# A change to a kernel

A Trainium2 kernel in Tile. Each change is traced through the code before it is run; then its result is given, and at the end why.

## The inputs

From the reference program:

~~~python
D_MODEL = 1024
BATCH = 1
SEQ = 512
DEPTH = 1
CHUNK = 64
Q_BLOCK = 128
EPS = 1e-6
D_FF = 2816
N_MOD = 9
GDN_HEADS = 4
GDN_DK = 128
GDN_DV = 128
CONV_K = 4
MLA_HEADS = 4
MLA_NOPE = 128
MLA_ROPE = 64
MLA_V = 128
MLA_Q_LORA = 384
MLA_KV_LORA = 256
ROPE_BASE = 10000.0
GDN_WIDTH = GDN_HEADS * GDN_DV
MLA_WIDTH = MLA_HEADS * MLA_V
MIX_WIDTH = GDN_WIDTH + MLA_WIDTH
IN_SPLITS = (GDN_HEADS * GDN_DK,
             GDN_HEADS * GDN_DK,
             GDN_WIDTH,
             GDN_WIDTH,
             GDN_HEADS,
             GDN_HEADS,
             MLA_Q_LORA,
             MLA_KV_LORA,
             MLA_ROPE)
N_IN = sum(IN_SPLITS)
IN_OFFSETS = tuple(int(o) for o in np.cumsum(IN_SPLITS)[:-1])
kernel_name = "hybrid_gdn_mla_macaron_adaln_block"
~~~

The reference program's inputs, by name, type and shape:

~~~text
x: float32 [1, 512, 1024]
c: float32 [1, 1024]
positions: int32 [1, 512]
w_ada: float32 [1, 1024, 9216]
b_ada: float32 [1, 9216]
ffn1_w_in: float32 [1, 1024, 5632]
ffn1_w_out: float32 [1, 2816, 1024]
w_in: float32 [1, 1024, 2760]
gdn_conv_w: float32 [1, 4, 1536]
gdn_a_log: float32 [1, 4]
gdn_dt_bias: float32 [1, 4]
gdn_norm_w: float32 [1, 128]
mla_q_norm_w: float32 [1, 384]
mla_w_uq: float32 [1, 384, 768]
mla_kv_norm_w: float32 [1, 256]
mla_w_ukv: float32 [1, 256, 1024]
qkn_q_nope: float32 [1, 128]
qkn_q_rope: float32 [1, 64]
qkn_k_nope: float32 [1, 128]
qkn_k_rope: float32 [1, 64]
mla_out_norm_w: float32 [1, 128]
w_out: float32 [1, 1024, 1024]
ffn2_w_in: float32 [1, 1024, 5632]
ffn2_w_out: float32 [1, 2816, 1024]
~~~

## The kernel

This version passes the check below. Parts that the changes do not touch are left out, as marked.

~~~python
import math
from contextlib import contextmanager
import numpy as np
import concourse.bass as bass
import concourse.tile as tile
from concourse import mybir
from concourse.masks import make_identity
from concourse._compat import with_exitstack
F32 = mybir.dt.float32
F32R = mybir.dt.float32r
I32 = mybir.dt.int32
AF = mybir.ActivationFunctionType
ALU = mybir.AluOpType
AX = mybir.AxisListType
P = 128
NT = 512
D = 1024
KT = D // P
# ... lines 19 to 22 left out
HALF = NT // 2
# ... lines 24 to 26 left out
SUMMED = (5, 7)
STEPS = {0: "up0", 1: "up1", 3: "s2", 4: "s3", 6: "s1", 9: "s4", 12: "gate1"}
def drain(*gens):
    gens = list(gens)
    while gens:
        for g in list(gens):
            if next(g, "end") == "end":
# ... lines 34 to 41 left out
class Side:
# ... lines 43 to 46 left out
    def step(self, n=1):
        for _ in range(n):
            while len(self.open) < self.wide and self.todo:
                self.open.append(self.todo.pop(0))
# ... lines 51 to 53 left out
            if next(self.open[self.at], "end") == "end":
                self.open.pop(self.at)
# ... lines 56 to 60 left out
class Rates:
    def __init__(self, sides, rates):
        self.sides, self.rates, self.at = sides, rates, 0
    def step(self, n=1):
        self.at += n
        for side, r in zip(self.sides, self.rates):
            side.step(int(self.at * r + .01) - int((self.at - n) * r + .01))
class Block:
    def __init__(self, ctx, tc, ins, out):
# ... lines 70 to 72 left out
        self.wp = ctx.enter_context(tc.tile_pool(name="wp", bufs=4))
# ... lines 74 to 84 left out
    def slot(self, dt=F32, s="s", late=False):
        pool = self.slots if not (late and self.late) else self.late
        return pool.tile([P, NT], dt, tag="slot", name=self.name(s))
# ... lines 88 to 96 left out
    def load(self, dst, src):
        return self.nc.sync.dma_start(dst, src)
    @contextmanager
    def traced(self):
# ... lines 101 to 103 left out
        found += every[next(k for k in reversed(range(len(every))) if every[k] is last) + 1:]
    def follow(self, ins, name):
        self.tc.add_manual_dep(ins, name, mybir.DependencyInfo(
            mybir.DependencyClass.NoSync, mybir.DependencyReason.DATA), reason="issue order")
    @contextmanager
    def in_order(self):
        with self.traced() as block:
            yield
        self.ends = {}
        for i in block:
            if i.engine in self.ends:
                self.follow(i, self.ends[i.engine])
            self.ends[i.engine] = i.name
    @contextmanager
    def matmuls_in_order(self, after=None):
# ... lines 119 to 128 left out
    def behind(self):
        ends = self.ends
        with self.traced() as block:
            yield
        for i in block:
            if i.engine in ends:
                self.follow(i, ends[i.engine])
# ... lines 136 to 156 left out
    def split_w(self, raw, hi, lo, dma=False):
        self.nc.scalar.copy(hi, raw)
        if dma:
            self.nc.scalar.activation(lo, raw, AF.Copy, scale=-1.0)
            self.nc.gpsimd.dma_start(lo.bitcast(F32), raw, accum_op=ALU.add)
            return
        self.nc.vector.tensor_tensor(out=lo, in0=raw, in1=hi.bitcast(F32), op=ALU.subtract)
# ... lines 164 to 166 left out
    def unit(self, src, kts=8, dma=False):
        raw, hi, lo = self.w_tiles()
        self.load(raw[:, :kts, :], src.rearrange("(k p) f -> p k f", p=P))
        self.split_w(raw[:, :kts, :], hi[:, :kts, :], lo[:, :kts, :], dma)
        return hi, lo
    def unit_wide(self, src, dma=False):
        raw, hi, lo = self.w_tiles()
        self.load(raw.rearrange("p (k e) f -> p k (e f)", k=4), src.rearrange("(k p) f -> p k f", p=P))
        self.split_w(raw, hi, lo, dma)
        half = lambda w, e: w.rearrange("p (k e) f -> p k e f", k=4)[:, :, e, :]
        return [(half(hi, e), half(lo, e)) for e in range(2)]
    def unit_krab(self):
        w = self.ins["w_in"][0]
        raw, hi, lo = self.w_tiles()
        self.nc.gpsimd.memset(raw[:, :, 72:], 0.0)
        self.load(raw[:, :, 0:64], w[:, 2696:2760].rearrange("(k p) f -> p k f", p=P))
        self.load(raw[:, :, 64:72], w[:, 2048:2056].rearrange("(k p) f -> p k f", p=P))
        self.split_w(raw, hi, lo)
        return hi, lo
    def plan_units(self):
        ins = self.ins
        cols = lambda w, c, dma=False: self.specs.append(lambda: self.unit(w[:, c:c + P], dma=dma))
# ... lines 189 to 195 left out
        self.specs.append(self.unit_krab)
# ... lines 197 to 200 left out
        for r in (4, 0):
            for t in range(0, KT, 2):
                self.specs.append(lambda r=r, t=t: self.unit_wide(ins["w_out"][0][r * P:(r + 4) * P, t * P:(t + 2) * P]))
        up(ins["ffn2_w_in"][0], 0, 2, True)
    def prefetch(self, n):
        while len(self.ready) < n and self.specs:
            self.ready.append(self.specs.pop(0)())
# ... lines 208 to 213 left out
    def next_unit(self, ahead=1):
        self.prefetch(1 + ahead)
        return self.ready.pop(0)
    def mm3(self, out, wh, wl, xh, xl, start, stop):
        mm = self.nc.tensor.matmul
        mm(out, wh, xh, start=start, stop=False)
        mm(out, wh, xl, start=False, stop=False)
        mm(out, wl, xh, start=False, stop=stop)
    def dense(self, p, unit, xs, ts=slice(0, NT), k0=0, k1=KT, last=KT - 1, off=0):
        hi, lo = unit
        for k in range(k0, k1):
            xh, xl = xs[k + off]
            self.mm3(p[:, ts], hi[:, k, :], lo[:, k, :], xh[:, ts], xl[:, ts], k + off == 0, k + off == last)
    def setup(self):
        nc, ins = self.nc, self.ins
        self.vecs = self.slot(s="vecs")[:, :P]
        self.load(self.vecs[72:80, :], ins["c"].rearrange("o (t p) -> (o t) p", p=P))
        self.load(self.vecs[0:72, :], ins["b_ada"].rearrange("o (t p) -> (o t) p", p=P))
        xd = ins["x"][0]
        self.xtok = [[self.slot(s="xt") for _ in range(2)] for _ in range(NB)]
        for b in range(NB):
            for j in range(2):
                self.load(self.xtok[b][j], xd[b * P:(b + 1) * P, j * NT:(j + 1) * NT])
        self.ident = self.const([P, P], s="ident")
        make_identity(nc, self.ident)
        self.ones = self.const([P, P], s="ones")
        nc.gpsimd.memset(self.ones, 1.0)
        self.mhalf = self.const([P, 16], s="mhalf")
        nc.gpsimd.memset(self.mhalf, -0.5)
        nc.scalar.activation(self.small(1, "warm"), self.ones[:, 0:1], AF.Silu)
    def phase0(self, tail):
        nc = self.nc
        xall = self.const([P, KT, NT], s="xT")
        self.xT = [xall[:, t, :] for t in range(KT)]
        ss = self.const([P, 2 * NB], s="ss")
        loads = [self.phase0_load(0), self.phase0_load(1)]
        pv = self.aux()
        nc.tensor.transpose(pv[:, :80], self.vecs[:80, :], self.ident[:80, :80])
        self.sc = self.const([P, 8], s="sc")
        nc.scalar.activation(self.sc, pv[:, 72:80], AF.Silu)
        self.vT = self.const([P, 72], s="vT")
        nc.vector.tensor_copy(self.vT, pv[:, :72])
        def raw(b, j):
            pt = self.aux()
            for t in range(4):
                nc.tensor.transpose(pt[:, t * P:(t + 1) * P], self.xtok[b][j][:, t * P:(t + 1) * P], self.ident)
            nc.vector.tensor_copy(xall[:, 4 * j:4 * j + 4, b * P:(b + 1) * P], pt.rearrange("p (t c) -> p t c", t=4))
        tiles = [(b, j) for b in range(NB) for j in range(2)]
        for b, j in tiles:
            nc.scalar.activation(self.slot(s="jk"), self.xtok[b][j], AF.Square, accum_out=ss[:, 2 * b + j:2 * b + j + 1])
        for i in (2, 0, 1, 3):
            raw(*tiles[i])
        v = self.small(NB, "v")
        nc.vector.tensor_reduce(out=v, in_=ss.rearrange("p (b j) -> p b j", j=2), axis=AX.X, op=ALU.add)
        r = self.rms_cols(v, NB, D)
        for i in (4, 5, 6):
            raw(*tiles[i])
        unread = self.aux()
        for _ in range(2):
            nc.tensor.matmul(unread, self.ident, self.xtok[0][0], start=True, stop=True)
        self.c1, self.c2 = self.const([P, KT], s="sh"), self.const([P, KT], s="s1")
        self.new_h()
        self.tm = [self.slot(s="tm") for _ in range(KT)]
        def columns(kt, sg, pg):
            k = slice(kt, kt + 1)
            sums = [pg[:, 256:257], pg[:, 257:258]]
            for m in range(2):
                part = sg[:, m * P:m * P + P]
                if kt in SUMMED:
                    nc.tensor.matmul(sums[m], part, self.ones[:, 0:1], start=True, stop=True)
                else:
                    nc.tensor.transpose(pg[:, 256 + m * P:256 + m * P + P], part, self.ident)
            if kt not in SUMMED:
                both = self.small(2, "cs")
                nc.vector.tensor_reduce(out=both, in_=pg[:, 256:].rearrange("p (m q r) -> p m q r", m=2, q=4)[:, :, :, 0],
                                        axis=AX.X, op=ALU.add)
                sums = [both[:, 0:1], both[:, 1:2]]
            nc.vector.tensor_tensor(out=self.c1[:, k], in0=sums[0], in1=self.vT[:, k], op=ALU.add)
            nc.vector.scalar_tensor_tensor(out=self.c2[:, k], in0=sums[1], scalar=1.0, in1=self.vT[:, 8 + kt:9 + kt],
                                           op0=ALU.add, op1=ALU.add)
        def high(kt):
# ... lines 295 to 307 stand in the diff
            nc.scalar.activation(hh, x, AF.Identity, scale=scale, bias=shift)
            nc.vector.tensor_scalar(out=m, in0=x, scalar1=scale, scalar2=None, op0=ALU.mult)
            if between:
                next(between)
            nc.vector.scalar_tensor_tensor(out=hl, in0=m, scalar=shift, in1=hh.bitcast(F32), op0=ALU.add, op1=ALU.subtract)
        xn = self.slot(s="xn")
        for b in range(NB):
            nc.vector.tensor_scalar(out=xn[:, b * P:(b + 1) * P], in0=self.xtok[b][0][:, :P], scalar1=r[:, b:b + 1],
                                    scalar2=None, op0=ALU.mult)
        dg = self.diag(r)
        cols = self.phase0_cols(0, loads[0][0])
        raw0, wh, wl = (x[:, :6, :] for x in loads[0][1])
        w = wh, wl
        nc.scalar.copy(wh, raw0)
        pt = self.aux()
        for b in range(NB):
            nc.tensor.transpose(pt[:, b * P:(b + 1) * P], xn[:, b * P:(b + 1) * P], self.ident)
        t, m = self.slot(s="hm"), self.tm[0]
        nc.vector.tensor_copy(t, pt)
        columns(0, *cols)
        hh, hl = self.h[0]
        nc.scalar.activation(hh, t, AF.Identity, scale=self.c2[:, 0:1], bias=self.c1[:, 0:1])
        nc.vector.tensor_scalar(out=m, in0=t, scalar1=self.c2[:, 0:1], scalar2=None, op0=ALU.mult)
        nc.vector.scalar_tensor_tensor(out=hl, in0=m, scalar=self.c1[:, 0:1], in1=hh.bitcast(F32), op0=ALU.add,
                                       op1=ALU.subtract)
# ... lines 333 to 386 stand in the diff
                    v.tensor_scalar(out=acc, in0=x, scalar1=sc, scalar2=None, op0=ALU.mult)
                else:
# ... lines 389 to 404 stand in the diff
        pg = self.aux()
        for q in range(4):
            for e in range(2):
                kc = 2 * q + e
                nc.tensor.matmul(pg[32 * q:32 * q + 32, :256], self.sc[:, kc:kc + 1].to_broadcast([P, 32]),
                                 a[:, kc], start=(e == 0), stop=(e == 1), tile_position=(0, 32 * q))
        sg = self.slot(s="sg")[:, :256]
        nc.scalar.copy(sg, pg[:, :256])
        return sg, pg
    def new_h(self):
        self.h = [(self.slot(F32R, "hh"), self.slot(F32R, "hl")) for _ in range(KT)]
    def rstd_diag(self, v):
        return self.diag(self.rms_cols(v, v.shape[1], D))
    def diag(self, r):
        nc = self.nc
        n = r.shape[1]
        dg = self.slot(s="dg")
        for i in range(n):
            nc.vector.tensor_scalar(out=dg[:, i * P:(i + 1) * P], in0=self.ident, scalar1=r[:, i:i + 1], scalar2=None,
                                    op0=ALU.mult)
        return dg
    def spread_diag(self, dg, n):
        nc = self.nc
        pr = self.aux()
        nc.tensor.matmul(pr[:, :n * P], self.ones, dg[:, :n * P], start=True, stop=True)
        rb = self.slot(s="rb")
        nc.scalar.copy(rb[:, :n * P], pr[:, :n * P])
        return rb
    def modulate(self, kts, ts, rb, scale, shift, kept=None):
        nc = self.nc
        w = ts.stop - ts.start
        def low(kt, t):
            hh, hl = self.h[kt]
            nc.vector.scalar_tensor_tensor(out=hl[:, ts], in0=t, scalar=shift[:, kt:kt + 1],
                                           in1=hh[:, ts].bitcast(F32), op0=ALU.add, op1=ALU.subtract)
        last = None
        for kt in kts:
            t = kept[kt][:, ts] if kept else self.slot(s="hm")[:, :w]
            nc.vector.scalar_tensor_tensor(out=t, in0=self.xT[kt][:, ts], scalar=scale[:, kt:kt + 1], in1=rb[:, :w],
                                           op0=ALU.mult, op1=ALU.mult)
            self.modulated = nc.scalar.activation(self.h[kt][0][:, ts], t, AF.Identity, bias=shift[:, kt:kt + 1]).ins.name
            if last:
                low(*last)
            last = (kt, t)
        low(*last)
    def square_in(self, t, ts, acc, pool=True):
        nc = self.nc
        w = ts.stop - ts.start
        if t == 0:
            nc.scalar.activation(acc[:, ts], self.xT[t][:, ts], AF.Square)
            return
        sq = self.slot(s="sq")
        self.squared = nc.scalar.activation(sq[:, :w], self.xT[t][:, ts], AF.Square).ins.name
        eng = nc.gpsimd if pool and w < NT and ts.start == 0 else nc.vector
        eng.tensor_tensor(out=acc[:, ts], in0=acc[:, ts], in1=sq[:, :w], op=ALU.add)
    def norm_half(self, half, acc, j, keep=False):
        ts = slice(half * HALF, half * HALF + HALF)
        dg = self.rstd_diag(self.colsum(acc[:, ts]))
        yield
        rb = self.spread_diag(dg, HALF // P)
        for k in range(0, KT, 2):
            self.modulate(range(k, k + 2), ts, rb, self.mod[j + 1], self.mod[j], self.tm if keep else None)
            yield
    def first_units(self, n, nb, lead, marks, before=None):
        units = [self.next_unit(ahead=0) for _ in range(n)]
        ps = [self.acc() for _ in range(n)]
        first = [(kt, i) for kt in range(KT) for i in range(lead)] + [(kt, i) for i in range(lead, n) for kt in range(KT)]
        mm = self.nc.tensor.matmul
        lag = 4
        def low(i, kt, ts):
            mm(ps[i][:, ts], units[i][1][:, kt, :], self.h[kt][0][:, ts], start=False, stop=kt == KT - 1)
        with self.matmuls_in_order(self.last_mm):
            ts = slice(0, HALF)
            for at, (kt, i) in enumerate(first):
                if i:
                    hi, (xh, xl) = units[i][0], self.h[kt]
                    mm(ps[i][:, ts], hi[:, kt, :], xh[:, ts], start=kt == 0, stop=False)
                    mm(ps[i][:, ts], hi[:, kt, :], xl[:, ts], start=False, stop=False)
                    if kt >= lag:
                        low(i, kt - lag, ts)
                    if kt == KT - 1:
                        for k in range(KT - lag, KT):
                            low(i, k, ts)
                else:
                    self.dense(ps[i], units[i], self.h, ts, kt, kt + 1)
                if at in marks:
                    next(nb, None)
# ... lines 492 to 494 left out
            for kt in range(KT):
# ... lines 496 to 510 left out
    def ada(self, groups, ahead, rest=4, early=0):
        nc = self.nc
        a1 = self.ins["w_ada"][0]
        steps = [(g, c, kc) for g in groups for c in g for kc in range(KT)]
        tiles, accs, waiting, loaded = {}, {}, [], 0
        def tile(i, s):
            return self.early.tile([P, NT], F32, tag="slot", name=self.name(s)) if i < early else self.slot(s=s)
        def load(to):
            nonlocal loaded
            for i in range(loaded, min(to, len(steps))):
                _, c, kc = steps[i]
                tiles[i] = tile(i, "ar")
                o = 2 * D + c * NT
                nc.gpsimd.dma_start(tiles[i], a1[kc * P:(kc + 1) * P, o:o + NT])
                loaded = i + 1
        load(ahead(0))
        yield
        for i, (g, c, kc) in enumerate(steps):
            a, sc = tiles.pop(i), self.sc[:, kc:kc + 1]
            if kc == 0:
                acc = accs[c] = tile(i + len(g) * KT, "aa")
# ... lines 532 to 534 left out
            load(i + ahead(i) + 1)
            if waiting and i >= waiting[0][0] and next(waiting[0][1], "end") == "end":
                waiting.pop(0)
            if (c, kc) == (g[-1], KT - 1):
                waiting.append((i + rest, self.ada_columns(g[0], [accs.pop(x) for x in g])))
# ... lines 540 to 585 left out
    def ffn1(self):
# ... lines 587 to 589 left out
        raws, split = {}, {}
# ... lines 591 to 594 left out
        def tail():
            for i in range(6, 10):
                raws[i] = self.raw_unit(w1, i)
            for i in (6, 7):
                drain(self.unit_split(raws, split, i))
        with self.in_order():
            with self.tc.tile_pool(name="p0", bufs=3) as self.p0:
# ... lines 602 to 607 left out
            close = self.ffn_pairs(w1, ins["ffn1_w_out"][0], lambda: self.mod[2], FIRST, raws, split, accs, side)
            last = self.tc.tile_pool(name="wx", bufs=3)
            leave = close(last.__enter__())
        with self.behind():
# ... lines 612 to 615 left out
    def raw_unit(self, w1, i):
        t = self.wp.tile([P, 8, P], F32, tag="wr", name=self.name("wr"))
        c = (i % 2) * DFF + (i // 2) * P
        self.load(t, w1[:, c:c + P].rearrange("(k p) f -> p k f", p=P))
        return t
    def unit_split(self, raws, split, i):
        hi, lo = (self.wp.tile([P, 8, P], F32R, tag=t, name=self.name(t)) for t in ("wh", "wl"))
        self.nc.scalar.copy(hi, raws[i])
        split[i] = hi, lo
        yield
        self.nc.vector.tensor_tensor(out=lo, in0=raws[i], in1=hi.bitcast(F32), op=ALU.subtract)
    def glu_steps(self, accs, f):
# ... lines 628 to 634 left out
        self.act.append((ah, al))
        yield
        nc.vector.tensor_tensor(out=al, in0=a, in1=ah.bitcast(F32), op=ALU.subtract)
    def staggered(self, steps):
        waiting = None
        for g in steps:
# ... lines 641 to 643 left out
            next(g, None)
            if waiting:
                next(waiting, None)
            waiting = g
        next(waiting, None)
    def store(self, t, blocks):
# ... lines 650 to 652 left out
        for i, b in enumerate(blocks):
            nc.tensor.transpose(p[:, i * P:(i + 1) * P], self.xT[t][:, b * P:(b + 1) * P], self.ident)
        o = self.slot(s="o")
        nc.scalar.copy(o[:, :n * P], p[:, :n * P])
        self.load(self.out[0][b0 * P:(b0 + n) * P, t * P:(t + 1) * P].rearrange("(b p) n -> p b n", p=P),
                  o[:, :n * P].rearrange("p (b n) -> p b n", b=n))
    def store_blocks(self, t):
        nc = self.nc
        o = self.slot(s="o")
        nc.vector.transpose(out=o, in_=self.xT[t])
        dst = self.out[0][:, t * P:(t + 1) * P].rearrange("(j a) n -> a j n", a=32)
        for i in range(0, P, 32):
            self.load(dst[:, :, i:i + 32], o[i:i + 32, :].rearrange("a (j b) -> a j b", b=32))
    def ffn2(self, nb):
        ins = self.ins
        w1 = ins["ffn2_w_in"][0]
        with self.tc.tile_pool(name="ws", bufs=1) as self.ws:
            ps = self.first_units(3, nb, 2, (8, 18, 15), self.modulated)
            with self.in_order():
                self.act = []
                self.new_sums(self.mod[6])
                close = self.ffn_pairs(w1, ins["ffn2_w_out"][0], lambda: self.mod[8], PLAIN, {},
                                       {3: self.next_unit(ahead=0)}, dict(enumerate(ps)))
        with self.tc.tile_pool(name="wx", bufs=3) as wx:
            with self.behind(), self.in_order():
# ... lines 678 to 682 left out
    def token_sums(self, k, which, late=False):
        nc, v = self.nc, self.nc.vector
        a, b = self.tm[k], self.tm[k + 4]
        lo, hi = slice(0, HALF), slice(HALF, NT)
# ... lines 687 to 702 left out
        for name, part in zip(names, (lo, hi)):
            self.T[name].append((fh[:, part], fl[:, part]))
# ... lines 705 to 707 left out
    def pair_tasks(self, w, f, base, add, room=None, side=None, early=False):
# ... lines 709 to 712 left out
        def tiles(names, tags, dt, bufs):
            for n, tag in zip(names, tags):
                r[n] = self.ws.tile([P, 2 * NT], dt, tag=tag, name=self.name(tag), bufs=bufs)
        def load():
            for n, c in (("g", f * P), ("u", DFF + f * P)):
                t = self.wp.tile([P, 8, P], F32, tag="wr", name=self.name("wr"))
                self.load(t, w[:, c:c + P].rearrange("(k p) f -> p k f", p=P))
                r[n] = flat(t)
        def sums():
# ... lines 722 to 728 left out
        def hi(name, src, part=slice(0, 2 * NT)):
            def go():
# ... lines 731 to 738 left out
                elif name == "y":
# ... lines 740 to 745 left out
        def lo(name, src, part=slice(0, 2 * NT)):
# ... lines 747 to 779 left out
        def act_low():
            al = self.slot(F32R, "al")
            v.tensor_tensor(out=al, in0=r["cc"], in1=r["ah"].bitcast(F32), op=ALU.subtract)
            self.act.append((r["ah"], al))
        r["do"] = dict(load=load, sums=sums, sums2=sums2)
        for n, src, part in (("u", "u", slice(0, 2 * NT)), ("x", "x", slice(0, 2 * NT)), ("y", "y", slice(0, 2 * NT)), ("g1", "g", B)):
            r["do"][n] = hi(n, src, part), lo(n, src, part)
        ahead = 2 if early else 0
        if side:
            before = ((-9 - ahead, load), (-6 - ahead, hi("u", "u")), (-5 - ahead, lo("u", "u")), (-4 - ahead, add_low),
                      (-5, sums), (-3, sums2), (-2, hi("x", "x")), (-1, lo("x", "x")), (-1, hi("y", "y")),
                      (0, lo("y", "y")), (0, hi("g1", "g", B)), (1, lo("g1", "g", B)))
        else:
            before = ((-11, load), (-7, sums), (-5, sums2), (-6, hi("u", "u")), (-4, lo("u", "u")), (-4, hi("x", "x")),
# ... lines 794 to 801 left out
    def product(self, r, what):
# ... lines 803 to 805 left out
        b = lambda k0, ts: [(self.h[k][0][:, ts], self.h[k][1][:, ts]) for k in range(k0, k0 + 4)]
# ... lines 807 to 811 left out
        mm, kw = self.nc.tensor.matmul, dict(skip_group_check=True)
        for k, (xh, xl) in enumerate(xs):
# ... lines 814 to 816 left out
            mm(out, wh, xh, start=start and k == 0, stop=False, **kw)
            mm(out, wh, xl, start=False, stop=False, **kw)
            mm(out, wl, xh, start=False, stop=stop and k == 3, **kw)
    def enter1(self, raws, split, products, glu, tick, side, w1):
        unit = lambda i: self.unit_split(raws, split, i)
        step = (side.step, 4)
        def load(i):
            raws[i] = self.raw_unit(w1, i)
        self.staggered([glu(0), (products, 6), unit(8), glu(1), (load, 10), unit(9), (products, 7), glu(2), (load, 11), step,
                        unit(10), (tick, -9), (products, 8), step, unit(11), glu(3), (tick, -6), (products, 9), step,
                        (tick, -4), (products, 10), step, (tick, -3), glu(4), (products, 11), step, glu(5)])
    def enter2(self, raws, split, products, glu, pairs, first, w1):
        do, do1 = pairs[0]["do"], pairs[1]["do"]
        unit = lambda i: self.unit_split(raws, split, i)
# ... lines 831 to 833 left out
        self.staggered([T(0), T(1), T(2), unit(4), glu(0), (products, 3), T(3), unit(5), (do["load"],), (products, 4), T(4),
                        glu(1), unit(6), T(5), (products, 5), of(do["sums"]), of(do["sums2"]), unit(7), (first[0],), T(6),
                        of(do["u"]), glu(2), (products, 6), of(do["x"]), (do1["load"],), T(7), of(do["y"]), of(tuple(first[1:])),
                        (products, 7), glu(3), of(do["g1"])])
    def ffn_pairs(self, w1, w2, gate, plain, raws, split, accs, side=None):
# ... lines 839 to 841 left out
        add = lambda at, go: tasks.setdefault(at, []).append(go)
# ... lines 843 to 849 left out
        def whole(g, f):
            def load(i):
                raws[i] = self.raw_unit(w1, i)
            for e in range(2):
                i, s, r = 2 * f + e, 8 * g + 4 * e, {}
                add(s - 9, lambda i=i: load(i))
                add(s - 4, lambda i=i, r=r: next(r.setdefault("g", self.unit_split(raws, split, i))))
                add(s - 3, lambda r=r: next(r["g"], None))
            r = {}
            tasks.setdefault(8 * g + 8, []).insert(0, lambda: next(r.setdefault("g", self.glu_steps(accs, f))))
            tasks.setdefault(8 * g + 9, []).insert(0, lambda: next(r["g"], None))
        def piece(g, f, o):
# ... lines 862 to 864 left out
            self.dense(accs[i], split[i], self.h, k0=k, k1=k + 2)
        for g, f in enumerate(grid):
            whole(g, f)
        if side:
            for i, k in enumerate((0, 4, 1, 5, 2, 6, 3, 7)):
                t = self.token_sums(k % 4, k // 4, True)
                for at in range(3):
                    add(5 * i + at, lambda t=t: next(t, None))
        def tick(to):
            for at in sorted(t for t in tasks if t <= to):
                for go in tasks.pop(at):
                    go()
        def finish(t, ts, p):
            nc.vector.scalar_tensor_tensor(out=self.xT[t][:, ts], in0=p[:, ts], scalar=gate()[:, t:t + 1],
                                           in1=self.xT[t][:, ts], op0=ALU.mult, op1=ALU.add)
        def down(k0, m, start, rate):
            r, first = {}, None
            def load(i):
                raw, hi, lo = self.w_tiles()
                self.load(raw.rearrange("p (k e) f -> p k (e f)", k=4),
                          w2[k0 * P:(k0 + m) * P, 2 * i * P:(2 * i + 2) * P].rearrange("(k p) f -> p k f", p=P))
                r[i] = raw, hi, lo
            def low(i):
                raw, hi, lo = r[i]
                nc.vector.tensor_tensor(out=lo, in0=raw, in1=hi.bitcast(F32), op=ALU.subtract)
            def k_step(t, k):
# ... lines 891 to 894 left out
                xh, xl = self.act[k0 + k]
                self.mm3(r["p"], half(hi), half(lo), xh, xl, k == 0, k == m - 1)
# ... lines 897 to 900 left out
            for i in range(KT // 2):
                s = at(2 * m * i)
                do = [lambda i=i: load(i), lambda i=i: nc.scalar.copy(r[i][1], r[i][0]), lambda i=i: low(i)]
                if s < 4 and not side:
                    first = do
                    continue
                for a, go in zip((8, 4, 3), do):
                    add(s - a, go)
            for t in range(KT):
                for k in range(m):
                    fill.setdefault(at(t * m + k), []).append(lambda t=t, k=k: k_step(t, k))
# ... lines 912 to 920 left out
        def products(i):
            accs[i] = self.aux() if i in ((6, 7) if side else (3,)) else self.acc()
            self.dense(accs[i], split[i], self.h)
        glu = lambda f: self.glu_steps(accs, f)
        if side:
            self.enter1(raws, split, products, glu, tick, side, w1)
        else:
            self.enter2(raws, split, products, glu, pairs, d0, w1)
        k0, m = 16, 6
        units, ends = {}, {}
        def unit_load(t):
            raw = self.wp.tile([P, 8, P], F32, tag="wr", name=self.name("wr"))[:, :m, :]
            self.load(raw, w2[k0 * P:(k0 + m) * P, t * P:(t + 1) * P].rearrange("(k p) f -> p k f", p=P))
            units[t] = [raw]
# ... lines 935 to 937 left out
        def unit_lo(t):
            raw, hi, lo = units[t]
            nc.vector.tensor_tensor(out=lo, in0=raw, in1=hi.bitcast(F32), op=ALU.subtract)
        def steps_of(t, a, b, ts=full):
            if t not in ends:
                ends[t] = self.aux() if t in ((3, 6, 7) if side else (3,)) else self.acc()
            self.dense(ends[t], units[t][1:], self.act[k0:], ts, a, b, m - 1)
# ... lines 945 to 951 left out
        for s in range(0, stop + 13):
            if s == begin - 7 and side:
                self.early_pool.__exit__(None, None, None)
                sums = self.tc.tile_pool(name="ws", bufs=1)
                self.ws = sums.__enter__()
# ... lines 957 to 962 left out
            for go in fill.pop(s, []):
# ... lines 964 to 971 left out
        if side:
            sums.__exit__(None, None, None)
            side.flush()
        first = (slice(0, HALF),) if side else ()
        def close(pool):
# ... lines 977 to 993 left out
            for t in range(4):
                ts = first[0] if first and t == 3 else full
                finish(t, ts, ends[t])
# ... lines 997 to 1002 left out
        def leave1():
            accum = self.accum
            halves = [slice(0, HALF), slice(HALF, NT)]
            with self.matmuls_in_order(self.ends[mybir.EngineType.PE]):
                for half, ts in enumerate(halves):
                    for t in range(4 - half, KT):
                        for k in (0, 3):
                            steps_of(t, k, k + 3, ts)
                            if half and (t, k) in ((3, 3), (5, 0), (5, 3)):
                                next(na, None)
                        finish(t, ts, ends[t])
                        self.square_in(t, ts, accum, False)
                        if not half and t in (4, KT - 1):
# ... lines 1016 to 1021 left out
        def leave2():
            for e in range(4):
                self.store_blocks(e)
            for t in range(4, KT - 1):
                steps_of(t, 0, m)
                finish(t, full, ends[t])
                if t < KT - 2:
                    self.store_blocks(t)
            t = KT - 1
            ends[t] = self.acc()
            for half in range(2):
                ts = slice(half * HALF, half * HALF + HALF)
                steps_of(t, 0, m, ts)
                finish(t, ts, ends[t])
# ... lines 1036 to 1043 left out
    def mixer_consts(self):
# ... lines 1045 to 1048 left out
        with self.tc.issue_after(self.loaded.ins):
            self.load(cw[:48, :], ins["gdn_conv_w"][0].rearrange("j (t p) -> (j t) p", p=P))
            self.load(pos_i, ins["positions"].rearrange("o (b p) -> (o b) p", p=P))
            row = 48
            self.vcol = {}
            for name, n in (("mla_q_norm_w", 3), ("mla_kv_norm_w", 2), ("gdn_norm_w", 1), ("qkn_q_nope", 1),
                            ("qkn_k_nope", 1), ("mla_out_norm_w", 1)):
                self.load(cw[row:row + n, :], ins[name].rearrange("o (t p) -> (o t) p", p=P))
# ... lines 1057 to 1059 left out
            for name, n in (("gdn_a_log", 4), ("gdn_dt_bias", 4), ("qkn_q_rope", 64), ("qkn_k_rope", 64)):
                self.load(vb[:, o:o + n], ins[name][0].partition_broadcast(P))
# ... lines 1062 to 1103 left out
    def masks(self):
# ... lines 1105 to 1108 left out
        self.emask = next(room)
# ... lines 1110 to 1112 left out
        self.triu = next(room)
# ... lines 1114 to 1116 left out
        pair = next(room)
# ... lines 1118 to 1133 left out
    def sincos(self, ang):
# ... lines 1135 to 1137 left out
        for bits in (9, 20, 32, 44):
            c = math.floor(rest * 2.0 ** bits) / 2.0 ** bits
            cs.append(c)
# ... lines 1141 to 1184 left out
    def split(self, src, nm):
        nc = self.nc
        hi, lo = self.slot(F32R, nm + "h"), self.slot(F32R, nm + "l")
        nc.scalar.copy(hi, src)
        nc.vector.tensor_tensor(out=lo, in0=src, in1=hi.bitcast(F32), op=ALU.subtract)
        return hi, lo
    def mul(self, out, a, b, eng=None):
        (eng or self.nc.vector).tensor_tensor(out=out, in0=a, in1=b, op=ALU.mult)
    def dense_units(self, n, side, steps, finish):
        for i in range(n):
            u, p = self.next_unit(), self.acc()
            for k in range(0, 8, 2):
                self.dense(p, u, self.h, k0=k, k1=k + 2)
                side.step(steps)
            finish(i, p)
    def latents(self, nb):
# ... lines 1201 to 1203 left out
        next(wq)
        next(wkv)
        ps = self.first_units(3, nb, 2, (7, 15, 14), self.modulated)
        def gather(ps):
            parts, acc = [], None
            for p in ps:
                parts.append(self.split(p, "lat"))
# ... lines 1211 to 1224 left out
        wq = next(wq)
        ps.append(self.proj())
        kp, acc = gather(ps)
        lkv = kp, self.rms_cols(self.colsum(acc), NB, 256)
        wkv = next(wkv)
        return lq, wq, lkv, wkv, s
    def lifts(self, lq, wq, lkv, wkv, s):
# ... lines 1232 to 1239 left out
        next(gates)
# ... lines 1241 to 1243 left out
    def up_weight(self, name, gain, kts, width):
        nc = self.nc
        w = self.ins[name][0]
        raws = [[self.slot(s="ur") for _ in range(kts)] for _ in range(2)]
        for g in range(2):
            for kt in range(kts):
                self.load(raws[g][kt][:, :width], w[kt * P:(kt + 1) * P, g * width:(g + 1) * width])
        yield
        out = []
        for g in range(2):
            parts = []
            for kt in range(kts):
                hi, lo = self.slot(F32R, "uh"), self.slot(F32R, "ul")
                gc = self.cwT[:, gain + kt:gain + kt + 1]
                raw = raws[g][kt][:, :width]
                nc.scalar.activation(hi[:, :width], raw, AF.Copy, scale=gc)
                nc.vector.scalar_tensor_tensor(out=lo[:, :width], in0=raw, scalar=gc, in1=hi[:, :width].bitcast(F32),
                                               op0=ALU.mult, op1=ALU.subtract)
                parts.append((hi, lo))
            out.append(parts)
        yield out
    def up_mm(self, parts, ws, width, b):
        p = self.acc()
        ts = slice(b * P, (b + 1) * P)
        for kt, (wh, wl) in enumerate(ws):
            xh, xl = parts[kt]
            self.mm3(p[:, :width], xh[:, ts], xl[:, ts], wh[:, :width], wl[:, :width], kt == 0, kt == len(parts) - 1)
# ... lines 1271 to 1282 left out
    def up_kv(self, lat, ws, gen):
# ... lines 1284 to 1286 left out
        for g in range(2):
            for b in range(NB):
# ... lines 1289 to 1293 left out
                if b % 2:
                    next(gen, None)
# ... lines 1296 to 1381 left out
    def squares(self, ft, keep=None):
        nc = self.nc
        ss = self.const([P, 16], s="l2")
        for p in range(NB):
# ... lines 1386 to 1388 left out
            if keep is not None:
                keep.append(self.slot(s="ktk"))
# ... lines 1391 to 1398 left out
        self.kt = []
# ... lines 1400 to 1424 left out
    def delta_a(self, kT):
        self.at = [self.slot(s="at") for _ in range(NB)]
        self.ed = []
        for h in range(4):
            self.ed.append(self.decay(h))
# ... lines 1430 to 1476 left out
    def inverse(self, p):
        nc = self.nc
        h4 = lambda x: x.rearrange("p (h d) -> p h d", h=4)
# ... lines 1480 to 1488 left out
        py = self.aux()
# ... lines 1490 to 1501 left out
        for j in range(0, P, 32):
            js = slice(j, j + 32)
            (nc.scalar.copy if j % 64 else nc.gpsimd.tensor_copy)(h4(un[js, :])[:, :, js], h4c(u[js, :]))
        yield
        py = self.aux()
# ... lines 1507 to 1522 left out
        for j in (0, 64):
            a = slice(j, j + 32)
            nc.vector.tensor_scalar(out=h4(un[a, :])[:, :, j + 32:j + 64], in0=h4c(pz[a, :P]), scalar1=-1.0,
# ... lines 1526 to 1534 left out
    def join(self):
        nc = self.nc
        h4 = lambda x: x.rearrange("p (h d) -> p h d", h=4)
        a, b = slice(0, 64), slice(64, P)
        over, prev = None, None
        for p in range(NB + 1):
# ... lines 1541 to 1545 left out
            for h in range(4):
                hs, first, last = slice(64 * h, 64 * h + 64), slice(h * P, h * P + 64), slice(h * P + 64, h * P + P)
                turn = []
                if p < NB:
                    turn.append(nc.tensor.matmul(py[b, hs], self.at[p][a, last], t[a, hs], start=True, stop=True,
                                                 tile_position=(0, 64)))
                if prev:
                    turn.append(nc.tensor.matmul(pz[a, hs], prev[1][b, hs], prev[0][b, last], start=True, stop=True,
# ... lines 1554 to 1558 left out
            if prev:
                nc.vector.tensor_scalar(out=h4(prev[0][a, :])[:, :, 64:],
# ... lines 1561 to 1567 left out
    def values(self, vT):
        h4 = lambda x: x.rearrange("p (h d) -> p h d", h=4)
        self.vb = []
        for p in range(NB):
            self.vb.append(self.slot(s="vb"))
            self.mul(h4(self.vb[p]), h4(self.token_major(vT, p)), self.bc(self.kn[:, 4 * p:4 * p + 4], 4))
            if p < NB - 1:
                self.mul(h4(self.kt[p]), h4(self.kt[p]), self.bc(self.kcd[:, 4 * p:4 * p + 4], 4))
# ... lines 1576 to 1585 left out
    def recur(self, p, kT):
        nc = self.nc
        h4 = lambda x: x.rearrange("p (h d) -> p h d", h=4)
# ... lines 1589 to 1594 left out
        else:
# ... lines 1596 to 1602 left out
            if not last:
                sg = self.slot(s="Sg")
                self.mul(h4(sg), h4(S), self.bc(self.gl[:, 4 * p:4 * p + 4], 4), nc.gpsimd)
# ... lines 1606 to 1660 left out
    def head_scale(self, o, r):
        on = self.slot(s="on")
        h4 = lambda x: x.rearrange("p (h d) -> p h d", h=4)
        self.mul(h4(on), h4(o), self.bc(r, 4))
# ... lines 1665 to 1672 left out
    def prep_q(self, q):
# ... lines 1674 to 1704 left out
        for g in range(2):
# ... lines 1706 to 1710 left out
            self.qrT.append(t)
# ... lines 1712 to 1717 left out
        for h in range(4):
            c = (h % 2) * 192
            self.qnT.append(self.head_tiles([q[b][h // 2][:, c:c + P] for b in range(NB)], self.gqn))
            yield
    def prep_k(self, kn):
# ... lines 1723 to 1751 left out
        for h in range(4):
            self.knT.append(self.head_tiles([kn[b][:, h * P:(h + 1) * P] for b in range(NB)], self.cwT[:, jk:jk + 1]))
# ... lines 1754 to 1771 left out
    def attend(self, i, g, v):
# ... lines 1773 to 1777 left out
        for p, h in zip(ps, heads):
# ... lines 1779 to 1786 left out
        for p, h in zip(ps, heads):
# ... lines 1788 to 1790 left out
            pr.append(self.slot(s="pr"))
# ... lines 1792 to 1808 left out
        for e, h in enumerate(heads):
# ... lines 1810 to 1812 left out
            if e:
                sq = self.slot(s="hn")
                nc.scalar.activation(sq[:, :2 * P], po[:, :2 * P], AF.Square)
                sums, ve = self.small(2, "as"), self.small(2, "va")
                cols = lambda x: x[:, 8 * g:8 * g + 8].rearrange("p (h b) -> p h b", h=2)[:, :, i]
                nc.vector.tensor_reduce(out=sums, in_=sq[:, :2 * P].rearrange("p (h d) -> p h d", h=2), axis=AX.X,
# ... lines 1819 to 1821 left out
                nc.vector.scalar_tensor_tensor(out=ve, in0=sums, scalar=1.0 / P, in1=ve, op0=ALU.mult, op1=ALU.add)
# ... lines 1823 to 1826 left out
        if self.left[g] == 0:
            ends = [self.attended(h, self.roots[:, 4 * h:4 * h + 4]) for h in heads]
            for e in ends:
                next(e)
            yield
            for _ in range(2):
                for e in ends:
                    next(e, None)
# ... lines 1835 to 1848 left out
    def mixer(self, nb):
# ... lines 1850 to 1858 left out
        def z_done(i, p):
            z = self.slot(s="z", late=True)
            nc.scalar.copy(z, p)
            self.zT.append(z)
        def conv_done(ct0, dst):
            def f(i, p):
                dst.append(self.conv(p, ct0 + i, dst is not kT))
# ... lines 1866 to 1926 left out
        with self.matmuls_in_order():
# ... lines 1928 to 1953 left out
            self.tm = [self.slot(s="tm") for _ in range(KT)]
# ... lines 1955 to 1957 left out
    def out_attended(self):
        nc = self.nc
        for t in range(KT):
# ... lines 1961 to 1963 left out
            for k in range(4):
                self.dense(p, u[t % 2], self.mixed[4:], k0=k, k1=k + 1, last=3)
                if k < 3:
                    yield
            nc.vector.scalar_tensor_tensor(out=self.xT[t], in0=p, scalar=self.mod[5][:, t:t + 1], in1=self.xT[t],
                                           op0=ALU.mult, op1=ALU.add)
            yield
    def out_half(self, half, accum, na=None):
# ... lines 1972 to 1975 left out
        for t in range(KT):
            if half == 0 and t % 2 == 0:
                self.wide.append(self.next_unit(ahead=1 if t < 6 else 0))
# ... lines 1979 to 1981 left out
            self.dense(p, self.wide[t // 2][t % 2], self.mixed, ts, k1=4, last=3)
            yield
            nc.vector.scalar_tensor_tensor(out=self.xT[t][:, ts], in0=p[:, ts], scalar=self.mod[5][:, t:t + 1],
                                           in1=self.xT[t][:, ts], op0=ALU.mult, op1=ALU.add)
            self.square_in(t, ts, accum)
            if na and t in (1, 2, 5):
                next(na, None)
# ... lines 1989 to 2015 left out
~~~

## The check

Each version is built for the chip and then run in the instruction-level simulator with its race detector on. The run must end, and the outputs must be finite and agree with the reference within bounds. A version can fail by a data race, a semaphore race, a deadlock, NaN or inf, wrong values, a read of memory that it has not written, or a refusal by the build. The simulator fills memory that was never written with NaN and refuses most reads of bytes that still belong to an earlier tile. Tile gives a tile its slot at its first write; tiles of one tag take their slots in the order in which the code first writes them, while other ready work may be reordered; a deadlock over slots is found when the kernel is built. The race detector takes semaphore waits and drains, with what follows from them, as order. Queue order serves between TensorE's matmuls and transposes, except in the row-tile case below; on another engine it does not order a compute instruction's write after an earlier compute instruction's read, whatever the distance. It also counts as data races, when nothing orders them, two engines on one PSUM bank and 32-partition quadrant, reads included; two matmuls from different row tiles of one tiling mode into one bank and quadrant; and two Pool instructions in which different Q7 cores both read or both write the same 16 partitions, the cores being counted from each operand's start partition. A wait on an engine's compute instruction covers its earlier compute instructions. Most reads of SBUF or PSUM bytes last written under another tensor's name are refused, padding included.

## Change 1, to the kernel above

~~~diff
--- before.py
+++ after.py
@@ -295,13 +295,12 @@
             raw, hi, lo = loads[kt][1]
             nc.scalar.copy(hi[:, :6, :], raw[:, :6, :])
             split[kt] = hi, lo
-            return raw, hi, lo
-        def low(raw, hi, lo):
+        def low(kt):
+            raw, hi, lo = loads[kt][1]
             nc.vector.tensor_tensor(out=lo[:, :6, :], in0=raw[:, :6, :], in1=hi[:, :6, :].bitcast(F32), op=ALU.subtract)
-        def normed(*kts):
-            for kt in kts:
-                self.xn[kt] = self.slot(s="xn")
-                nc.vector.tensor_tensor(out=self.xn[kt], in0=self.xT[kt], in1=rb, op=ALU.mult)
+        def normed(kt):
+            self.xn[kt] = self.slot(s="xn")
+            nc.vector.tensor_tensor(out=self.xn[kt], in0=self.xT[kt], in1=rb, op=ALU.mult)
         def modulated(kt, between):
             x, m, (hh, hl) = self.xn.pop(kt), self.tm[kt], self.h[kt]
             scale, shift = self.c2[:, kt:kt + 1], self.c1[:, kt:kt + 1]
@@ -333,54 +332,41 @@
         nc.vector.tensor_tensor(out=wl, in0=raw0, in1=wh.bitcast(F32), op=ALU.subtract)
         raw(*tiles[7])
         pu = [self.acc() for _ in range(3)] + [self.aux() for _ in range(3)]
-        split, sums, later, self.xn = {0: w}, {}, None, {}
+        split, sums, self.xn = {0: w}, {}, {}
+        does = dict(h=high, l=low, n=normed, s=lambda kt: next(sums[kt]))
+        order = ("h1 l1 h2 l2 n3", "n4 n5 h3 l3", "n6 n7", "h4 l4 h5 s5", "l5", "h6 l6 h7 s7", "l7")
         for kt in range(KT):
-            (hi, lo), (xh, xl) = split.pop(kt), self.h[kt]
             more = kt + 1 < KT
             if kt + 2 < KT:
-                loads.append(self.phase0_load(kt + 2))
+                loads.append(self.phase0_load(kt + 2, [x[1] for x in loads[kt + 1:]] if kt + 2 in SUMMED else [], kt + 3 in SUMMED))
+            (hi, lo), (xh, xl) = split.pop(kt), self.h[kt]
             if kt > 0 and more and kt + 1 not in SUMMED:
                 cols = self.phase0_cols(kt + 1, loads[kt + 1][0])
-            if kt + 2 in SUMMED:
-                sums[kt + 2] = self.summed(loads[kt + 2][0])
             for j in range(6):
                 nc.tensor.matmul(pu[j], hi[:, j, :], xh, start=kt == 0, stop=False)
             if kt == 0:
                 rb = self.spread_diag(dg, NB)
                 cols = self.phase0_cols(1, loads[1][0])
-                normed(1, 2)
+                normed(1)
+                normed(2)
             for j in range(6):
-                if j == (2 if kt == 0 else 0) and more:
+                if j == (2 if kt == 0 else 4 if kt + 1 in SUMMED else 0) and more:
+                    if kt + 2 in SUMMED:
+                        sums[kt + 2] = self.summed(loads[kt + 2][0], *((0, 3, 4) if kt == 3 else (0, 2, 3)))
+                        next(sums[kt + 2])
                     columns(kt + 1, *(next(sums[kt + 1]) if kt + 1 in SUMMED else cols))
-                    between = sums.get(kt + 2)
-                    modulated(kt + 1, between)
-                    if kt == 0:
-                        later = high(1)
-                    if later:
-                        low(*later)
-                        later = None
-                    if kt == 1:
-                        normed(4, 5)
-                    if kt + 2 < KT:
-                        later = high(kt + 2)
-                    if between:
-                        next(between)
-                    elif later:
-                        low(*later)
-                        later = None
-                    if kt == 0:
-                        normed(3)
-                    if kt == 2:
-                        normed(6, 7)
+                    modulated(kt + 1, sums.get(kt + 2))
+                    for do in order[kt].split():
+                        does[do[0]](int(do[1]))
                 if j == 1 and not more:
                     tail()
                 nc.tensor.matmul(pu[j], hi[:, j, :], xl, start=False, stop=False)
                 nc.tensor.matmul(pu[j], lo[:, j, :], xh, start=False, stop=kt == KT - 1)
         return pu
-    def summed(self, a):
+    def summed(self, a, *ends):
         v = self.nc.vector
         acc = self.slot(s="as")[:, :256]
-        for k0, k1 in ((0, 1), (1, 8)):
+        for k0, k1 in zip(ends, (*ends[1:], KT)):
             for kc in range(k0, k1):
                 sc, x = self.sc[:, kc:kc + 1], a[:, kc].rearrange("p m n -> p (m n)")
                 if kc == 0:
@@ -389,16 +375,21 @@
                     v.scalar_tensor_tensor(out=acc, in0=x, scalar=sc, in1=acc, op0=ALU.mult, op1=ALU.add)
             yield
         yield acc, self.aux()
-    def phase0_load(self, kt):
+    def phase0_load(self, kt, behind=(), later=False):
         a1, win = self.ins["w_ada"][0], self.ins["ffn1_w_in"][0]
         a = self.p0.tile([P, KT, 2, P], F32, tag="ar", name=self.name("ar"))
         w = self.w_tiles()
         def ada():
             for m in range(2):
                 self.load(a[:, :, m, :], a1[:, m * D + kt * P:m * D + (kt + 1) * P].rearrange("(k p) n -> p k n", p=P))
+        def weights(kt, w):
+            self.loaded = self.load(w[0][:, :6, :].rearrange("p (m j) f -> p m (j f)", m=2),
+                                    win[kt * P:(kt + 1) * P, :].rearrange("p (m f) -> p m f", m=2)[:, :, :384])
         ada()
-        self.loaded = self.load(w[0][:, :6, :].rearrange("p (m j) f -> p m (j f)", m=2),
-                  win[kt * P:(kt + 1) * P, :].rearrange("p (m f) -> p m f", m=2)[:, :, :384])
+        if behind:
+            weights(kt - 1, behind[-1])
+        if not later:
+            weights(kt, w)
         return a, w
     def phase0_cols(self, kt, a):
         nc = self.nc
~~~

### Trace

1. Hunks in order.
- Hunk one: `high` no longer returns its tiles. `low(kt)` fetches `raw, hi, lo` from `loads[kt][1]`. `normed` takes one index.
- Hunk two: `later` is gone and `sums` starts as a dict. `order` and `does` drive high/low/normed/sum steps. `split.pop` moves below the load. `phase0_load` gets `behind` and `later`. The modulation point moves to j == 4 for kt = 4 and 6. `summed` is created inside the j loop.
- Hunk three: `summed` takes segment starts. `phase0_load` can postpone the weight DMA of one unit and issue it after the next unit's ada DMAs. Tags touched are `ar` (p0, 3 slots), `wr`/`wh`/`wl` (wp, 4 slots) and `slot`, plus one aux PSUM tile for each sum.

2. Is every raw weight tile written once, with its own rows? `loads` starts with units 0 and 1, both with `behind=()` and `later=False`, so both are loaded.
- kt=0: `phase0_load(2, [], False)`, since 3 is not in SUMMED; raw2 is loaded.
- kt=1: unit 3, with 4 not in SUMMED; loaded.
- kt=2: unit 4, with 5 in SUMMED, so `later=True`; only ar4 is loaded.
- kt=3: `loads` holds units 0..4 when the argument is evaluated, before the append. `loads[4:]` is unit 4 alone, so `behind=[w4]`. `weights(4, w4)` runs, then `weights(5, w5)`.
- kt=4: unit 6 with `later=True`, ada only.
- kt=5: `loads[6:]` is unit 6 alone; `weights(6, w6)`, then `weights(7, w7)`, because 8 is not in SUMMED.
The inner parameter `kt` shadows the outer one, so `win[kt * P:(kt + 1) * P, :]` takes the rows of unit 4 or 6. `behind[-1]` is a (raw, hi, lo) tuple and `w[0]` is its raw. All eight tiles are written exactly once.

3. Does any `high` or `low` read a raw before its DMA is traced? A string for each kt:
- kt=0, "h1 l1 h2 l2 n3": raw1 comes from before the loop, raw2 from the start of kt=0.
- kt=1, "h3 l3": raw3 at the start of kt=1.
- kt=2: no weight step, so raw4, still unwritten, is not touched.
- kt=3, "h4 l4 h5": raw4 and raw5 were both traced at the top of this trip.
- kt=4, "l5": hi5 is written at kt=3.
- kt=5, "h6 l6 h7": raw6 and raw7 were traced at the top.
- kt=6, "l7".
The string has seven entries, indices 0..6. At kt=7 `more` is false, so `order[7]` is never evaluated. Tile takes each DMA-to-copy order from the tracked write and read.

4. Are hi and lo ready for `split.pop(kt)`? split[0] is preset. split[1] and split[2] are set at kt=0, 3 at kt=1, 4 and 5 at kt=3, 6 and 7 at kt=5. Each is set before trip kt pops it. lo5 is written at kt=4 and lo7 at kt=6, each before its matmuls `lo[:, j, :]` of trips 5 and 7. No NaN path appears here.

5. The normalised tiles. `normed(1)` and `normed(2)` follow `rb = self.spread_diag(dg, NB)`. n3 is at kt=0, n4 and n5 at kt=1, n6 and n7 at kt=2. `self.xn.pop(kt + 1)` asks for 1 at kt=0, 4 at kt=3 and 7 at kt=6. All exist, each popped once.

6. Does the generator of `summed` hand back the right item? For kt=3, `zip((0, 3, 4), (3, 4, 8))` gives segments 0..2, 3 and 4..7, three bare yields and then `yield acc, self.aux()`. The nexts are: creation (first), `between` in `modulated(4, sums.get(5))` (second), "s5" (third), and `columns(5, *next(sums[5]))` at kt=4 (fourth, the pair). For kt=5, (0, 2, 3) gives 0..1, 2 and 3..7, with "s7" third and kt=6 fourth. The `kc == 0` branch runs first and initialises acc. All eight terms are summed in the old order, so the value is unchanged. At the other kt, `sums.get(kt + 2)` is None. At kt=4 it asks for 6 and at kt=6 for 8, both absent. A finished entry is never reused.

7. The j position. kt=0 uses 2, kt=4 and kt=6 use 4, the rest 0. All are below 6, so each body with `more` runs once. h[5] is first consumed at trip 5, and the later point in trip 4 still comes before it. At kt = 3 and 5 the point is j=0, where the sums are created.

8. PSUM. `pu` holds six tiles for the whole loop. At kt=3 the pg of `phase0_cols(4)` is read by `columns(4)`. The aux for unit 5 is asked for only at kt=4, where no `phase0_cols` runs because 5 is in SUMMED. At kt=5 `phase0_cols(6)` takes an aux whose predecessor's last reader, the vector ops of `columns(5)`, is already traced in trip 4. At most one such tile is live beside pu, apart from kt=0, where nothing changed. `BankOverlapTracker` and distinct banks cover cross-engine access to a bank. The TensorE row tile does not change, since the column work keeps row 0.

9. Slot cycles under `in_order`, which pins every engine to code order.
- `ar`, three slots: ar5 at kt=3 needs ar2, last read by `phase0_cols(2)` in trip 1. ar6 needs ar3 (trip 2). ar7 at kt=5 needs ar4, read in trip 3. Every release comes earlier in the code than its user.
- `wr`, four slots: raw4 needs raw0, raw5 needs raw1, raw6 needs raw2 and raw7 needs raw3, the latest read being `low(3)` in trip 1. First-write order is still 0,1,...,7. In `tail`, raws 6..9 replace raw4..raw7, whose last read is l7 in trip 6.
- `wh`: during trip 3, hi3, hi4 and hi5 are live; during trip 5, hi5, hi6 and hi7; the tail has hi7 plus two. Three of four slots are in use. `wl` has fewer.

10. `slot`: acc of `summed` is now first written before `modulated(4)` reads xn4. Earlier it came after both reads of xn4, so one more slot is live at that moment. Could that exhaust the pool? The pool size is in lines left out. At that point the live tiles are h[0..3] (8), tm[0..3] (4), xn4..7 (4), sg and acc, about 18. By the end of the same loop h (16) and tm (8) alone hold 24, so this moment is not the peak. At kt=5 the count is about 12+6+2+2 = 22, also below 24.

11. `self.loaded` ends as the unit 7 DMA, as before, and `issue_after(self.loaded.ins)` still finds an instruction. The operands of every compute instruction have unchanged dtypes and memories. The postponed DMA is the same access pattern, only later on the sync queue. No explicit semaphore exists to be lost.

12. Weighing: no step leads to a failure. The riskiest new access is the read of raw4 and raw6 after their postponed load. It is closed by `weights(kt - 1, behind[-1])` at the top of trips 3 and 5, ahead of "h4" and "h6". What remains uncertain is the unseen size of the slot pool. The forecast is that the version passes.

Verdict before the run: it passes the check (chance of passing: 91 in 100).

### Result

The version passed the check. It also gave the right result on a Trainium2 chip.

## Why change 1 passed

A near version read memory that it had not written, or went out of bounds:

~~~text
RuntimeError: Attempt to read data for sbuf tensor wr108_383 (id: 92) accessed memory that's potentially conflicting with
  - wr17_109 (line 165, id: 22)
~~~

From that version to this one:

~~~diff
--- before.py
+++ after.py
@@ -335,5 +335,5 @@
         split, sums, self.xn = {0: w}, {}, {}
         does = dict(h=high, l=low, n=normed, s=lambda kt: next(sums[kt]))
-        order = ("h1 l1 h2 l2 n3", "n4 n5 h3 l3", "n6 n7 h4 l4", "h5 s5", "l5", "h6 l6 h7 s7", "l7")
+        order = ("h1 l1 h2 l2 n3", "n4 n5 h3 l3", "n6 n7", "h4 l4 h5 s5", "l5", "h6 l6 h7 s7", "l7")
         for kt in range(KT):
             more = kt + 1 < KT
@@ -353,5 +353,5 @@
                 if j == (2 if kt == 0 else 4 if kt + 1 in SUMMED else 0) and more:
                     if kt + 2 in SUMMED:
-                        sums[kt + 2] = self.summed(loads[kt + 2][0], *((0, 1, 2) if kt == 3 else (0, 2, 3)))
+                        sums[kt + 2] = self.summed(loads[kt + 2][0], *((0, 3, 4) if kt == 3 else (0, 2, 3)))
                         next(sums[kt + 2])
                     columns(kt + 1, *(next(sums[kt + 1]) if kt + 1 in SUMMED else cols))
~~~

`phase0_load(4, ...)` runs in trip kt=2 with `later=True`, so only its `ar` tile is loaded. The DMA into raw4 is issued in trip kt=3, by `weights(kt - 1, behind[-1])`. The code therefore needs no read of raw4 before that trip. The order string keeps this: trip 2 is "n6 n7" and trip 3 is "h4 l4 h5 s5", after the load at the top of the trip. Units 6 and 7 follow the same pattern in trip 5.

The near version had "n6 n7 h4 l4" in trip 2. There `nc.scalar.copy(hi[:, :6, :], raw[:, :6, :])` for unit 4 precedes the first write of raw4. Tile gives a slot at the first write, so the bytes still belonged to an earlier `wr` tile. The message refuses exactly such a read: `wr108_383` against `wr17_109`, likely raw4 against a previous holder of its slot, since the message does not name the units. The other differing line, (0, 1, 2) against (0, 3, 4), only moves the cuts between segments of a sum and reads `ar`, not `wr`. The deciding rule, write before read under the tile's own name, comes from the check and the message. What the near version would do on a chip was not run.

The trace in hindsight. Steps 2 and 3 decided it: raw4 "still unwritten, is not touched" in trip 2, and written at the top of trip 3, which is exactly the near version's fault. Step 12 names the same read as the riskiest.

Step 9 has one false count, "`wl` has fewer". In trip 0 lo0, lo1 and lo2 are live, and in the tail lo7 plus the two from `drain(self.unit_split(...))`: three, the same as `wh`, still within 4 slots. Step 1 places the change to `summed` in hunk three; the diff has it in hunk two, and hunk three changes only `phase0_load`. Nothing in the forecast rests on that.

Step 10 left the `slot` pool size open because its lines are left out; its counts of 18, 22 and 24 recount correctly, and the pass settles that the space suffices. The tags of `w_tiles` also rest on left-out lines.

To carry over. When a load is postponed to a later trip, list for each unit the trip that issues its DMA and the trip of its first read, especially where a schedule string places the reads by hand.
